# A change to a kernel

A Trainium2 kernel in Tile. Each change is traced through the code before it is run; then its result is given, and at the end why.

## The inputs

From the reference program:

~~~python
D_MODEL = 1024
BATCH = 1
SEQ = 1024
DEPTH = 1
GLA_HEADS = 4
GLA_DK = 64
GLA_DV = 128
GLA_KEY = GLA_HEADS * GLA_DK
GLA_VAL = GLA_HEADS * GLA_DV
GLA_RANK = 16
GLA_TAU = 16.0
GLA_CHUNK = 64
SGU_HEADS = 4
SGU_CHUNK = 128
SGU_W = 512
SGU_DH = SGU_W // SGU_HEADS
CONV_GROUPS = 4
CONV_W = 512
CONV_K = 3
N_BRANCH = 3
D_FF = 2816
FFN_CONV_K = 3
EPS = 1e-6
IN_SPLITS = (GLA_KEY, GLA_KEY, GLA_VAL, GLA_VAL, GLA_RANK, SGU_W, SGU_W, CONV_W, CONV_W, CONV_W, N_BRANCH * D_MODEL)
IN_COLS = 2 * GLA_KEY + 2 * GLA_VAL + GLA_RANK + 2 * SGU_W + 3 * CONV_W + N_BRANCH * D_MODEL
kernel_name = 'hybrid_gla_sgu_shortconv_convffn'
_first_inputs = setup_inputs
_narrow_inputs = setup_inputs
~~~

The reference program's inputs, by name, type and shape:

~~~text
x: float32 [1, 1024, 1024]
norm_mix: float32 [1, 1024]
w_in: float32 [1, 1024, 7184]
gla_w_alpha: float32 [1, 16, 256]
gla_b_alpha: float32 [1, 256]
gla_norm: float32 [1, 512]
gla_w_out: float32 [1, 512, 1024]
sgu_ln_g: float32 [1, 512]
sgu_ln_b: float32 [1, 512]
sgu_ws: float32 [1, 4, 128, 128]
sgu_bs: float32 [1, 4, 128]
sgu_w_out: float32 [1, 512, 1024]
conv_w: float32 [1, 3, 512]
conv_w_out: float32 [1, 512, 1024]
w_o: float32 [1, 1024, 1024]
norm_ffn: float32 [1, 1024]
ffn_w_up: float32 [1, 1024, 5632]
ffn_conv_w: float32 [1, 3, 5632]
ffn_conv_b: float32 [1, 5632]
ffn_w_down: float32 [1, 2816, 1024]
norm_final: float32 [1024]
~~~

## The kernel

This version passes the check below.

~~~python
from contextlib import ExitStack
import numpy as np
import concourse.bass as bass
import concourse.tile as tile
from concourse import mybir
from concourse._compat import with_exitstack
from concourse.masks import make_identity
F32 = mybir.dt.float32
F32R = mybir.dt.float32r
I32 = mybir.dt.int32
AF = mybir.ActivationFunctionType
ALU = mybir.AluOpType
P = 128
T = 1024
D = 1024
NK = D // P
NT = T // P
HALF = 512
D_FF = 2816
NF = D_FF // P
EPS = 1e-6
GROUPS = (6, 6, 6, 4)
C_Q, C_K, C_V, C_GO, C_AL, C_SU, C_SV, C_CB, C_CC, C_CX, C_GT = (
    0, 256, 512, 1024, 1536, 1552, 2064, 2576, 3088, 3600, 4112)
V_NM, V_NF, V_BA, V_GN, V_CW, V_FW, V_FB, V_N = 0, 8, 16, 18, 22, 34, 166, 210
def plan():
    names = ["wv0", "wv1", "wv2", "wv3"]
    names += ["cc0", "cx0", "cb0", "q0", "k0", "cc1", "cx1", "cb1", "q1", "k1",
              "cc2", "cx2", "cb2", "cc3", "cx3", "cb3"]
    def merge(b):
        r = []
        for dt in range(NK):
            r.append(f"gt{b}{dt}")
            if dt % 2 == 0:
                r.append(f"y{b}{dt}")
        return r
    names += merge(2) + [f"go{h}" for h in range(4)] + merge(0)
    names += ["sv0", "sv1", "sv2", "sv3"] + [f"su{h}" for h in range(4)] + merge(1)
    names += [f"wo{dt}" for dt in range(NK)]
    f0 = 0
    ups = []
    for gi, g in enumerate(GROUPS):
        ups.append([(f"fg{f}", f"fu{f}") for f in range(f0, f0 + g)])
        f0 += g
    for gi, g in enumerate(GROUPS):
        for f, pair in enumerate(ups[gi]):
            if gi == 0 or f > 0:
                names += list(pair)
        if gi + 1 < len(GROUPS):
            names += list(ups[gi + 1][0])
            names += [f"dn{gi}{dt}" for dt in range(NK)]
        else:
            names += [f"dr{f}" for f in range(f0 - g, f0)]
    return names
def width(name):
    if name.startswith("wv"):
        return 2 * 528
    if name.startswith("dn"):
        return GROUPS[int(name[2])] * P
    return 1024
def host_layout(inp):
    w_in = inp["w_in"][0]
    w_up = inp["ffn_w_up"][0]
    w_dn = inp["ffn_w_down"][0]
    outs = (inp["gla_w_out"][0], inp["sgu_w_out"][0], inp["conv_w_out"][0])
    cols = {"q": C_Q, "k": C_K, "go": C_GO, "su": C_SU, "cb": C_CB, "cc": C_CC, "cx": C_CX}
    def kt(w):
        n, c = w.shape
        return w.reshape(n // P, P, c).transpose(1, 0, 2).reshape(-1)
    starts = np.cumsum((0,) + GROUPS)
    parts = []
    for name in plan():
        if name[:2] == "wv":
            r = slice(256 * int(name[2]), 256 * int(name[2]) + 256)
            parts.append(kt(np.concatenate([w_in[r, C_AL:C_AL + 16], w_in[r, C_V:C_V + 512]], axis=1)))
        elif name[:2] == "sv":
            r = slice(256 * int(name[2]), 256 * int(name[2]) + 256)
            parts.append(kt(w_in[r, C_SV:C_SV + 512]))
        elif name[:2] == "gt":
            c = C_GT + int(name[2]) * D + int(name[3]) * P
            parts.append(kt(w_in[:, c:c + P]))
        elif name[:2] == "wo":
            c = int(name[2]) * P
            parts.append(kt(inp["w_o"][0][:, c:c + P]))
        elif name[:2] in ("fg", "fu"):
            c = int(name[2:]) * P + (D_FF if name[1] == "u" else 0)
            parts.append(kt(w_up[:, c:c + P]))
        elif name[:2] == "dn":
            g, c = int(name[2]), int(name[3]) * P
            parts.append(kt(w_dn[starts[g] * P:starts[g + 1] * P, c:c + P]))
        elif name[:2] == "dr":
            f = int(name[2:])
            parts.append(w_dn[f * P:f * P + P].reshape(-1))
        elif name[0] == "y":
            w = outs[int(name[1])]
            c = int(name[2]) * P
            parts.append(np.stack([w[:, c:c + P], w[:, c + P:c + 2 * P]])
                         .reshape(2, 4, P, P).transpose(2, 0, 1, 3).reshape(-1))
        else:
            h = int(name[-1])
            c = cols[name[:-1]] + h * P
            parts.append(kt(w_in[:, c:c + P]))
    wst = np.concatenate(parts)
    def pv(v):
        return v.reshape(-1, P).T
    fw, cw = inp["ffn_conv_w"][0], inp["conv_w"][0]
    vec = np.concatenate(
        [pv(inp["norm_mix"][0]), pv(inp["norm_ffn"][0]), pv(inp["gla_b_alpha"][0]), pv(inp["gla_norm"][0])]
        + [pv(cw[i]) for i in range(3)] + [pv(fw[i]) for i in range(3)] + [pv(inp["ffn_conv_b"][0])], axis=1)
    xt = inp["x"][0].reshape(NT, P, NK, P).transpose(0, 3, 2, 1)
    wst_t = inp["sgu_ws"][0].transpose(2, 0, 1)
    rows = np.concatenate([inp["sgu_ln_g"][0], inp["sgu_ln_b"][0], inp["sgu_bs"][0].reshape(-1), inp["norm_final"]])
    arr = {"wst": wst, "vec": vec, "xt": xt, "x": inp["x"][0], "ws": wst_t, "wal": inp["gla_w_alpha"][0], "rows": rows}
    return {k: np.ascontiguousarray(v) for k, v in arr.items()}
@with_exitstack
def trunk_kernel(ctx: ExitStack, tc: tile.TileContext, wst, vec, xt, x, ws, wal, rows, out):
    nc = tc.nc
    const = ctx.enter_context(tc.tile_pool(name="const", bufs=1))
    sm = ctx.enter_context(tc.tile_pool(name="sm", bufs=2))
    hpool = ctx.enter_context(tc.tile_pool(name="hpool", bufs=1))
    wpool = ctx.enter_context(tc.tile_pool(name="wpool", bufs=3))
    bpool = ctx.enter_context(tc.tile_pool(name="bpool", bufs=25))
    big = ctx.enter_context(tc.tile_pool(name="big", bufs=3, space=bass.MemoryType.PSUM))
    sml = ctx.enter_context(tc.tile_pool(name="sml", bufs=2, space=bass.MemoryType.PSUM))
    ctx.enter_context(tc.manual_schedule(engines={mybir.EngineType.SP}))
    def B(shape=(P, T), dt=F32, name="b"):
        return bpool.tile(list(shape), dt, name=name, tag="b")
    def PS():
        return big.tile([P, T], F32, name="ps", tag="ps")
    def PSS():
        return sml.tile([P, HALF], F32, name="pss", tag="pss")
    def f(ap):
        return ap.bitcast(F32)
    def mm(o, l, r, start, stop):
        nc.tensor.matmul(o, lhsT=l, rhs=r, start=start, stop=stop)
    names = plan()
    offs = {}
    o = 0
    for n in names:
        offs[n] = o
        o += P * width(n)
    shapes = {}
    ready = {}
    pos = [0]
    def prep_next():
        if pos[0] >= len(names):
            return
        n = names[pos[0]]
        pos[0] += 1
        w = width(n)
        raw = B((P, w), name="wbr") if n[:2] == "wv" else wpool.tile([P, w], F32, name="raw", tag="raw", bufs=2)
        nc.sync.dma_start(out=raw, in_=wst[offs[n]:offs[n] + P * w].rearrange("(p n) -> p n", p=P))
        if n[:2] in ("wv", "sv", "dr"):
            hi, lo = B((P, w), F32R, "wbh"), B((P, w), F32R, "wbl")
        else:
            hi = wpool.tile([P, w], F32R, name="whi", tag="whi")
            lo = wpool.tile([P, w], F32R, name="wlo", tag="wlo")
        nc.scalar.copy(hi, raw)
        eng = nc.vector if n in ("wv0", "wv2") else nc.gpsimd
        eng.tensor_tensor(lo, raw, f(hi), op=ALU.subtract)
        ready[n] = (hi, lo)
    def weights(n, ahead=2):
        i = names.index(n)
        while pos[0] < min(len(names), i + 1 + ahead):
            prep_next()
        return ready.pop(n)
    def kview(w, c=P):
        return tuple(t.rearrange("p (k c) -> p k c", c=c) for t in w)
    def dense(ps, w, mh, ml, halves=(0, 1), k0=0):
        hi, lo = w
        n = hi.shape[1]
        for k in range(n):
            for hf in halves:
                s = slice(hf * HALF, hf * HALF + HALF)
                mm(ps[:, s], hi[:, k], mh(k0 + k)[:, s], k == 0, False)
                mm(ps[:, s], hi[:, k], ml(k0 + k)[:, s], False, False)
                mm(ps[:, s], lo[:, k], mh(k0 + k)[:, s], False, k == n - 1)
    def split(t, eng=None):
        hi, lo = B(dt=F32R, name="hi"), B(dt=F32R, name="lo")
        nc.scalar.copy(hi, t)
        (eng or nc.vector).tensor_tensor(lo, t, f(hi), op=ALU.subtract)
        return hi, lo
    vecs = const.tile([P, V_N], F32, name="vecs")
    nc.sync.dma_start(out=vecs, in_=vec)
    eps = const.tile([P, 1], F32, name="eps")
    nc.vector.memset(eps, EPS)
    warm = const.tile([P, 1], F32, name="warm")
    nc.scalar.activation(warm, eps, AF.Sqrt)
    xps, xrows = [], []
    def load_x(c):
        xp = wpool.tile([P, NK, P], F32, name="xp", tag="wlo" if c % 2 else "whi")
        if c == 0:
            nc.sync.dma_start(out=xp[:, 0:4], in_=xt[c, :, 0:4])
            nc.sync.dma_start(out=xp[:, 4:8], in_=xt[c, :, 4:8])
        else:
            nc.sync.dma_start(out=xp, in_=xt[c])
        xps.append(xp)
    def load_rows(c):
        xr = B(name="xr")
        nc.sync.dma_start(out=xr, in_=x[c * P:c * P + P])
        xrows.append(xr)
    load_x(0)
    ident = const.tile([P, P], F32, name="ident")
    make_identity(nc, ident)
    ones = const.tile([P, P], F32, name="ones")
    nc.vector.memset(ones, 1.0)
    walpha = const.tile([16, 256], F32, name="walpha")
    mask = const.tile([P, P], F32, name="mask")
    nc.gpsimd.memset(mask, 1.0)
    nc.gpsimd.affine_select(mask, mask, pattern=[[1, P]], compare_op=ALU.is_ge, fill=0.0, base=0,
                            channel_multiplier=-1)
    nc.gpsimd.memset(mask[0:64, 64:128], 0.0)
    dec = const.tile([P, 2, 16], F32, name="dec")
    def col(i):
        return vecs[:, i:i + 1]
    h_hi = hpool.tile([P, NK, T], F32R, name="h_hi")
    h_lo = hpool.tile([P, NK, T], F32R, name="h_lo")
    rst = const.tile([P, NT], F32, name="rst")
    xhl = {}
    def scale_piece(c):
        xp = xps[c]
        eng = nc.vector if c < 2 else nc.gpsimd
        hi, lo = B((P, NK, P), F32R, "xgh"), B((P, NK, P), F32R, "xgl")
        parts = (slice(0, 4), slice(4, 8)) if c == 0 else (slice(0, 8),)
        for ks in parts:
            n = ks.stop - ks.start
            g = vecs[:, V_NM + ks.start:V_NM + ks.stop].unsqueeze(2).broadcast_to([P, n, P])
            eng.tensor_tensor(xp[:, ks], xp[:, ks], g, op=ALU.mult)
            nc.scalar.copy(hi[:, ks], xp[:, ks])
        for ks in parts:
            nc.vector.tensor_tensor(lo[:, ks], xp[:, ks], f(hi)[:, ks], op=ALU.subtract)
        xhl[c] = (xp, hi, lo)
    def rstd_of(rs, ps, n):
        nc.scalar.activation(rs, ps, AF.Sqrt, scale=1.0 / n, bias=eps)
        nc.vector.reciprocal(rs, rs)
    def spread(ps, j, r):
        mm(ps[:, j * P:j * P + P], r.broadcast_to([P, P]), ident, True, True)
    def rstd_piece(c):
        rs = rst[:, c:c + 1]
        nc.scalar.activation(xrows[c], xrows[c], AF.Square, accum_out=rs)
        rstd_of(rs, rs, D)
    spreads = {}
    def spread_piece(c):
        spreads[c] = PSS()
        spread(spreads[c], 0, rst[:, c:c + 1])
    def norm_piece(c):
        xg = xhl[c][0]
        cs = slice(c * P, c * P + P)
        ps = spreads.pop(c)
        nc.vector.tensor_tensor(xg, xg, ps[:, :P].unsqueeze(1).broadcast_to([P, NK, P]), op=ALU.mult)
        nc.scalar.copy(h_hi[:, :, cs], xg)
        nc.vector.tensor_tensor(h_lo[:, :, cs], xg, f(h_hi)[:, :, cs], op=ALU.subtract)
    def hh(k):
        return h_hi[:, k]
    def hl(k):
        return h_lo[:, k]
    vas = [B((P, 2, 528), name="va") for _ in range(4)]
    ET = mybir.EngineType
    ps = PSS()
    for _ in range(20):
        mm(ps[:, :P], ones, ones, True, True)
    with tc.manual_schedule(engines={ET.PE, ET.Activation, ET.DVE, ET.Pool}):
        scale_piece(0)
        wv = [kview(weights(f"wv{i}", 0), 528) for i in range(4)]
        load_rows(0)
        for c in (1, 2):
            load_x(c)
            load_rows(c)
        nc.sync.dma_start(out=walpha, in_=wal)
        scale_piece(1)
        rstd_piece(0)
        for c in range(NT):
            if c + 3 < NT:
                load_x(c + 3)
                load_rows(c + 3)
            _, xh, xl = xhl[c]
            ps = PS()
            for i, (q, part) in enumerate(((0, 0), (1, 0), (0, 1), (2, 0), (1, 1), (3, 0), (2, 1), (3, 1))):
                w = wv[q][part]
                for k in (2 * q, 2 * q + 1):
                    for o0, i0, n in ((0, 0, 272), (HALF, 272, 256)):
                        r = w[:, k % 2, i0:i0 + n]
                        mm(ps[:, o0:o0 + n], xh[:, k], r, i == 0 and k == 0, i == 7 and k == 7)
                        if part == 0:
                            mm(ps[:, o0:o0 + n], xl[:, k], r, False, False)
            spread_piece(c)
            if c + 2 < NT:
                scale_piece(c + 2)
            if c + 1 < NT:
                rstd_piece(c + 1)
            va = vas[c // 2]
            rs = rst[:, c:c + 1]
            nc.scalar.activation(va[:, c % 2, 0:272], ps[:, 0:272], AF.Copy, scale=rs)
            nc.scalar.activation(va[:, c % 2, 272:528], ps[:, HALF:HALF + 256], AF.Copy, scale=rs)
            norm_piece(c)
            if c > 4:
                prep_next()
    decays = {}
    def decay(p):
        ps = PS()
        for hf in range(2):
            s = slice(hf * HALF, hf * HALF + HALF)
            mm(ps[:, s], walpha[:, p * P:p * P + P], alrt[0:16, s], True, True)
        t1, t2 = B(name="t1"), B(name="t2")
        ba = col(V_BA + p)
        nc.scalar.activation(t2, ps, AF.Abs, bias=ba)
        nc.vector.tensor_scalar(t1, ps, ba, 0.0, op0=ALU.add, op1=ALU.min)
        nc.scalar.activation(t2, t2, AF.Exp, scale=-1.0)
        nc.scalar.activation(t2, t2, AF.Ln, bias=ones[:, 0:1])
        nc.vector.tensor_tensor(t1, t1, t2, op=ALU.subtract)
        reset = B(name="reset")
        nc.gpsimd.memset(reset, 1.0)
        nc.gpsimd.memset(reset.rearrange("p (n c) -> p n c", c=64)[:, :, 0:1], 0.0)
        b = B(name="cum")
        nc.vector.tensor_tensor_scan(b, reset, t1, 0.0, op0=ALU.mult, op1=ALU.add)
        b3 = b.rearrange("p (n c) -> p n c", c=64)
        ee = B(name="ee")
        nc.gpsimd.tensor_tensor(ee.rearrange("p (n c) -> p n c", c=64),
                                b3[:, :, 63:64].broadcast_to([P, 16, 64]), b3, op=ALU.subtract)
        nc.scalar.activation(dec[:, p], b3[:, :, 63], AF.Exp, scale=1.0 / 16.0)
        e1, e2 = B(name="e1"), B(name="e2")
        nc.scalar.activation(e1, b, AF.Exp, scale=1.0 / 16.0)
        nc.scalar.activation(e2, b, AF.Exp, scale=-1.0 / 16.0)
        nc.scalar.activation(ee, ee, AF.Exp, scale=1.0 / 16.0)
        decays[p] = (e1, e2, ee)
    qk = {}
    def qk_pair(p):
        e1, e2, ee = decays[p]
        w = kview(weights(f"q{p}"))
        ps = PS()
        dense(ps, w, hh, hl)
        nc.vector.scalar_tensor_tensor(e1, ps, 0.125, e1, op0=ALU.mult, op1=ALU.mult)
        w = kview(weights(f"k{p}"))
        ps = PS()
        dense(ps, w, hh, hl)
        nc.vector.tensor_tensor(e2, ps, e2, op=ALU.mult)
        nc.vector.tensor_tensor(ee, ps, ee, op=ALU.mult)
        qk[p] = (e1, e2, ee)
    ots = [None] * 4
    carry = {}
    def gla_unit(p, hf):
        q_t, k_t, k_e = qk[p]
        tk = [slice((hf * 4 + j) * P, (hf * 4 + j) * P + P) for j in range(4)]
        ps = PSS()
        for j in range(4):
            nc.tensor.transpose(out=ps[:, j * P:j * P + P], in_=k_e[:, tk[j]], identity=ident)
        kp = B((P, 4, P), name="kp")
        nc.scalar.copy(kp, ps.rearrange("p (j c) -> p j c", c=P))
        cps = [PSS(), PSS()]
        for j in range(4):
            c = hf * 4 + j
            va = vas[c // 2]
            for r in range(2):
                if c == 7 and r == 1:
                    continue
                rs = slice(r * 64, r * 64 + 64)
                for e in range(2):
                    h = p * 2 + e
                    mm(cps[r][e * 64:e * 64 + 64, j * P:j * P + P], kp[rs, j, e * 64:e * 64 + 64],
                       va[rs, c % 2, 16 + h * P:16 + h * P + P], True, True)
        st = carry.get(p)
        if st is None:
            st = B((P, 8, P), name="st")
        nx = B((P, 8, P), name="st") if hf == 0 else None
        for n in range(8):
            g = hf * 8 + n
            if g == 15:
                continue
            cs_ = cps[n % 2][:, (n // 2) * P:(n // 2) * P + P]
            dst = st[:, n + 1] if n < 7 else nx[:, 0]
            if g == 0:
                nc.vector.tensor_copy(dst, cs_)
            else:
                nc.vector.scalar_tensor_tensor(dst, st[:, n], dec[:, p, g:g + 1], cs_, op0=ALU.mult, op1=ALU.add)
        carry[p] = nx
        sps = [PSS(), PSS()]
        for j in range(4):
            for e in range(2):
                es = slice(e * 64, e * 64 + 64)
                mm(sps[e][:, j * P:j * P + P], k_t[es, tk[j]], q_t[es, tk[j]], True, True)
        scs = []
        for e in range(2):
            sc = B((P, 4, P), name="sc")
            nc.gpsimd.memset(sc, 0.0)
            nc.vector.copy_predicated(sc, mask.bitcast(I32).unsqueeze(1).broadcast_to([P, 4, P]),
                                      sps[e].rearrange("p (j c) -> p j c", c=P))
            scs.append(sc)
        for e in range(2):
            h = p * 2 + e
            es = slice(e * 64, e * 64 + 64)
            ps = PSS()
            for j in range(4):
                c = hf * 4 + j
                va = vas[c // 2]
                mm(ps[:, j * P:j * P + P], va[:, c % 2, 16 + h * P:16 + h * P + P], scs[e][:, j], True, False)
                for r in range(2):
                    if c == 0 and r == 0:
                        continue
                    n = 2 * j + r
                    mm(ps[:, n * 64:n * 64 + 64], st[es, n], q_t[es, c * P + r * 64:c * P + r * 64 + 64],
                       False, r == 1)
            if ots[h] is None:
                ots[h] = B(name="ot")
            nc.scalar.copy(ots[h][:, hf * HALF:hf * HALF + HALF], ps)
    yc = []
    cv = {}
    def conv_c(c):
        ps = PS()
        w = kview(weights(f"cc{c}"))
        dense(ps, w, hh, hl, halves=(0,))
        dense(ps, w, hh, hl, halves=(1,))
        cv[c] = B(name="cct")
        nc.scalar.copy(cv[c], ps)
    def conv_x(c):
        ps = PS()
        dense(ps, kview(weights(f"cx{c}")), hh, hl)
        z = B((P, T + 2), name="z")
        nc.gpsimd.memset(z[:, 0:2], 0.0)
        nc.vector.tensor_tensor(z[:, 2:T + 2], ps, cv[c], op=ALU.mult)
        y = B(name="y")
        nc.scalar.activation(y, z[:, 2:T + 2], AF.Identity, scale=col(V_CW + 8 + c))
        nc.vector.scalar_tensor_tensor(y, z[:, 1:T + 1], col(V_CW + 4 + c), y, op0=ALU.mult, op1=ALU.add)
        nc.vector.scalar_tensor_tensor(y, z[:, 0:T], col(V_CW + c), y, op0=ALU.mult, op1=ALU.add)
        cv[c] = y
    def conv_b(c):
        y = cv.pop(c)
        ps = PS()
        dense(ps, kview(weights(f"cb{c}")), hh, hl)
        nc.vector.tensor_tensor(y, ps, y, op=ALU.mult)
        yc.append(split(y))
    def conv(c):
        conv_c(c)
        conv_x(c)
        conv_b(c)
    conv_c(0)
    conv_x(0)
    alrt = B(name="alrt")
    for hf in range(2):
        ps = PSS()
        for j in range(4):
            c = hf * 4 + j
            nc.tensor.transpose(out=ps[0:16, j * P:j * P + P], in_=vas[c // 2][:, c % 2, 0:16], identity=ident)
        nc.scalar.copy(alrt[0:16, hf * HALF:hf * HALF + HALF], ps[0:16])
    decay(0)
    conv_b(0)
    qk_pair(0)
    gla_unit(0, 0)
    conv(1)
    gla_unit(0, 1)
    decay(1)
    qk_pair(1)
    gla_unit(1, 0)
    conv(2)
    gla_unit(1, 1)
    conv(3)
    ones_r = const.tile([P, P], F32R, name="ones_r")
    nc.vector.tensor_copy(ones_r, ones)
    def head_norm(h):
        sq = B(name="osq")
        nc.scalar.activation(sq, ots[h], AF.Square)
        hi, lo = split(sq)
        for hf in range(2):
            s = slice(hf * HALF, hf * HALF + HALF)
            ps = PSS()
            mm(ps, ones_r, hi[:, s], True, False)
            mm(ps, ones_r, lo[:, s], False, True)
            nc.scalar.activation(sq[:, s], ps, AF.Sqrt, scale=1.0 / P, bias=eps)
        nc.vector.reciprocal(sq, sq)
        nc.vector.scalar_tensor_tensor(ots[h], ots[h], col(V_GN + h), sq, op0=ALU.mult, op1=ALU.mult)
    for h in range(4):
        head_norm(h)
    merged = [None] * NK
    mhl = [None] * NK
    def merge(b, act):
        wy = None
        for dt in range(NK):
            ps = PS()
            dense(ps, kview(weights(f"gt{b}{dt}")), hh, hl)
            sg = B(name="sg")
            nc.scalar.activation(sg, ps, AF.Sigmoid)
            if dt % 2 == 0:
                wy = kview(weights(f"y{b}{dt}"))
            ps = PS()
            w = tuple(t[:, (dt % 2) * 4:(dt % 2) * 4 + 4] for t in wy)
            dense(ps, w, lambda k: act[k][0], lambda k: act[k][1])
            if b == 2:
                nc.vector.tensor_tensor(sg, ps, sg, op=ALU.mult)
                merged[dt] = sg
                continue
            nc.vector.tensor_tensor(sg, ps, sg, op=ALU.mult)
            m = merged[dt]
            if b == 0:
                nc.gpsimd.tensor_tensor(m, m, sg, op=ALU.add)
            else:
                nc.vector.tensor_tensor(m, m, sg, op=ALU.add)
                mhl[dt] = split(m)
    merge(2, yc)
    ya = []
    for h in range(4):
        ps = PS()
        dense(ps, kview(weights(f"go{h}")), hh, hl)
        sg = B(name="sgo")
        nc.scalar.activation(sg, ps, AF.Sigmoid)
        nc.vector.tensor_tensor(sg, ps, sg, op=ALU.mult)
        nc.vector.tensor_tensor(sg, sg, ots[h], op=ALU.mult)
        ya.append(split(sg))
    merge(0, ya)
    wsv = [kview(weights(f"sv{i}", 0), 512) for i in range(4)]
    lngb = B((P, 2, 512), name="lngb")
    nc.sync.dma_start(out=lngb.rearrange("p a c -> p (a c)"), in_=rows[0:1024].partition_broadcast(P))
    bst = B((P, 8, P), name="bst")
    nc.sync.dma_start(out=bst[:, 0:4].rearrange("p a c -> p (a c)"), in_=rows[1024:1536].partition_broadcast(P))
    nc.sync.dma_start(out=bst[:, 4:8], in_=ws)
    wsm = bst[:, 4:8]
    nc.gpsimd.affine_select(wsm, wsm, pattern=[[0, 4], [1, P]], compare_op=ALU.is_ge, fill=0.0, base=0,
                            channel_multiplier=-1)
    mvs = const.tile([P, NT, 2], F32, name="mvs")
    vns = [B((P, 2, 512), name="vn") for _ in range(4)]
    for c in range(NT):
        cs = slice(c * P, c * P + P)
        ps = PSS()
        for k in range(NK):
            hi, lo = wsv[k // 2]
            mm(ps, h_hi[:, k, cs], hi[:, k % 2], k == 0, False)
            mm(ps, h_hi[:, k, cs], lo[:, k % 2], False, False)
            mm(ps, h_lo[:, k, cs], hi[:, k % 2], False, k == NK - 1)
        vn = vns[c // 2][:, c % 2]
        nc.scalar.activation(vn, ps, AF.Gelu_apprx_tanh)
        st6 = sm.tile([P, 6], F32, name="st6")
        nc.vector.bn_stats(st6, vn)
        nc.vector.bn_aggr(mvs[:, c], st6)
    us = []
    for h in range(4):
        ps = PS()
        dense(ps, kview(weights(f"su{h}")), hh, hl)
        u = B(name="u")
        nc.scalar.activation(u, ps, AF.Gelu_apprx_tanh)
        us.append(u)
        if h == 0:
            rstd = const.tile([P, NT], F32, name="rstd")
            nc.scalar.activation(rstd, mvs[:, :, 1], AF.Sqrt, bias=eps)
            nc.vector.reciprocal(rstd, rstd)
            for c in range(NT):
                vn = vns[c // 2][:, c % 2]
                nc.vector.tensor_scalar(vn, vn, mvs[:, c, 0:1], rstd[:, c:c + 1], op0=ALU.subtract, op1=ALU.mult)
                nc.gpsimd.tensor_tensor(vn, vn, lngb[:, 0], op=ALU.mult)
                nc.gpsimd.tensor_tensor(vn, vn, lngb[:, 1], op=ALU.add)
    yb = []
    for h in range(4):
        ps = PS()
        for c in range(NT):
            mm(ps[:, c * P:c * P + P], vns[c // 2][:, c % 2, h * P:h * P + P], wsm[:, h], True, True)
        t = B(name="mx")
        nc.vector.tensor_tensor(t.rearrange("p (c t) -> p c t", t=P), ps.rearrange("p (c t) -> p c t", t=P),
                                bst[:, h].unsqueeze(1).broadcast_to([P, NT, P]), op=ALU.add)
        nc.vector.tensor_tensor(t, t, us[h], op=ALU.mult)
        yb.append(split(t))
    merge(1, yb)
    x2 = [None] * NK
    acc = B(name="acc")
    sums = [None, None]
    def wo_tile(dt, w, ps, halves):
        for hf in halves:
            dense(ps, w, lambda k: mhl[k][0], lambda k: mhl[k][1], halves=(hf,))
            s = slice(hf * HALF, hf * HALF + HALF)
            nc.vector.tensor_tensor(x2[dt][:, s], ps[:, s], x2[dt][:, s], op=ALU.add)
            if dt == 0:
                nc.scalar.activation(acc[:, s], x2[dt][:, s], AF.Square)
                continue
            sq = B((P, HALF), name="xsq")
            nc.scalar.activation(sq, x2[dt][:, s], AF.Square)
            eng = nc.gpsimd if dt < NK - 1 else nc.vector
            eng.tensor_tensor(acc[:, s], acc[:, s], sq, op=ALU.add)
            if dt == NK - 1:
                sums[hf] = PSS()
                for j in range(4):
                    mm(sums[hf][:, j * P:j * P + P], acc[:, hf * HALF + j * P:hf * HALF + j * P + P], ones, True, True)
    def load_x2(dt):
        x2[dt] = B(name="x2")
        nc.sync.dma_start(out=x2[dt].rearrange("p (c t) -> p c t", t=P), in_=xt[:, :, dt].rearrange("c p t -> p c t"))
    for dt in range(6):
        load_x2(dt)
        wo_tile(dt, kview(weights(f"wo{dt}")), PS(), (0, 1))
    load_x2(6)
    load_x2(7)
    w6, w7 = kview(weights("wo6")), kview(weights("wo7"))
    h_hi = hpool.tile([P, NK, T], F32R, name="h_hi")
    h_lo = hpool.tile([P, NK, T], F32R, name="h_lo")
    rst2 = const.tile([P, NT], F32, name="rst2")
    def norm_half(hf):
        s = slice(hf * HALF, hf * HALF + HALF)
        rs = rst2[:, hf * 4:hf * 4 + 4]
        rstd_of(rs, sums[hf].rearrange("p (j c) -> p j c", c=P)[:, :, 0], D)
        ps = PSS()
        for j in range(4):
            spread(ps, j, rst2[:, hf * 4 + j:hf * 4 + j + 1])
        for k in range(NK):
            t = B((P, HALF), name="h2")
            nc.vector.scalar_tensor_tensor(t, x2[k][:, s], col(V_NF + k), ps, op0=ALU.mult, op1=ALU.mult)
            nc.scalar.copy(h_hi[:, k, s], t)
            eng = nc.gpsimd if k % 2 else nc.vector
            eng.tensor_tensor(h_lo[:, k, s], t, f(h_hi)[:, k, s], op=ALU.subtract)
    p6, p7 = PS(), PS()
    wo_tile(6, w6, p6, (0,))
    wo_tile(7, w7, p7, (0,))
    wo_tile(6, w6, p6, (1,))
    norm_half(0)
    wo_tile(7, w7, p7, (1,))
    norm_half(1)
    def taps(ps, j):
        t = B(name="tap")
        nc.scalar.activation(t, ps, AF.Identity, scale=col(V_FW + 88 + j), bias=col(V_FB + j))
        nc.vector.scalar_tensor_tensor(t[:, 1:T], ps[:, 0:T - 1], col(V_FW + 44 + j), t[:, 1:T],
                                       op0=ALU.mult, op1=ALU.add)
        nc.vector.scalar_tensor_tensor(t[:, 2:T], ps[:, 0:T - 2], col(V_FW + j), t[:, 2:T],
                                       op0=ALU.mult, op1=ALU.add)
        return t
    act = {}
    def up_post(fi, pg, pu):
        tg = taps(pg, fi)
        nc.scalar.activation(tg, tg, AF.Silu)
        tu = taps(pu, NF + fi)
        nc.vector.tensor_tensor(tg, tg, tu, op=ALU.mult)
        act[fi] = split(tg)
    def up(fi):
        pg = PS()
        dense(pg, kview(weights(f"fg{fi}")), hh, hl)
        pu = PS()
        dense(pu, kview(weights(f"fu{fi}")), hh, hl)
        up_post(fi, pg, pu)
    wg0, wu0, wg1 = (kview(weights(n)) for n in ("fg0", "fu0", "fg1"))
    first = [PS(), PS(), PS()]
    for hf in range(2):
        for ps, w in zip(first, (wg0, wu0, wg1)):
            dense(ps, w, hh, hl, halves=(hf,))
    up_post(0, first[0], first[1])
    pu = PS()
    dense(pu, kview(weights("fu1")), hh, hl)
    up_post(1, first[2], pu)
    nfin = None
    f0 = 0
    for gi, g in enumerate(GROUPS):
        fs = list(range(f0, f0 + g))
        f0 += g
        for fi in fs:
            if fi not in act:
                up(fi)
        if gi + 1 < len(GROUPS):
            up(f0)
            for dt in range(NK):
                w = kview(weights(f"dn{gi}{dt}"))
                ps = PS()
                dense(ps, w, lambda k: act[fs[k]][0], lambda k: act[fs[k]][1])
                nc.vector.tensor_tensor(x2[dt], ps, x2[dt], op=ALU.add)
        else:
            wd = [weights(f"dr{fi}") for fi in fs]
            nfin = wpool.tile([P, D], F32, name="nfin", tag="wlo")
            nc.sync.dma_start(out=nfin, in_=rows[1536:2560].partition_broadcast(P))
            def tokens_major(c):
                ps = PS()
                for dt in range(NK):
                    nc.tensor.transpose(out=ps[:, dt * P:dt * P + P], in_=x2[dt][:, c * P:c * P + P], identity=ident)
                t = wpool.tile([P, D], F32, name="ot", tag="whi")
                nc.scalar.copy(t, ps)
                return t
            ot = tokens_major(0)
            for c in range(NT):
                cs = slice(c * P, c * P + P)
                ps = PS()
                fs_ = sm.tile([P, 4], F32, name="fss")
                sq = wpool.tile([P, D], F32, name="fsq", tag="raw", bufs=2)
                for hf in range(2):
                    s = slice(hf * HALF, hf * HALF + HALF)
                    for i, fi in enumerate(fs):
                        a, l = act[fi]
                        hi, lo = wd[i]
                        mm(ps[:, s], a[:, cs], hi[:, s], i == 0, False)
                        mm(ps[:, s], a[:, cs], lo[:, s], False, False)
                        mm(ps[:, s], l[:, cs], hi[:, s], False, i == g - 1)
                    nc.vector.tensor_tensor(ot[:, s], ps[:, s], ot[:, s], op=ALU.add)
                    nc.scalar.activation(sq[:, s], ot[:, s], AF.Square, accum_out=fs_[:, hf:hf + 1])
                    nc.vector.tensor_tensor(ot[:, s], ot[:, s], nfin[:, s], op=ALU.mult)
                nxt = tokens_major(c + 1) if c + 1 < NT else None
                nc.vector.tensor_tensor(fs_[:, 2:3], fs_[:, 0:1], fs_[:, 1:2], op=ALU.add)
                rstd_of(fs_[:, 2:3], fs_[:, 2:3], D)
                nc.scalar.activation(ot[:, 0:HALF], ot[:, 0:HALF], AF.Copy, scale=fs_[:, 2:3])
                nc.sync.dma_start(out=out[cs, 0:HALF], in_=ot[:, 0:HALF])
                nc.vector.tensor_scalar(ot[:, HALF:D], ot[:, HALF:D], fs_[:, 2:3], None, op0=ALU.mult)
                nc.sync.dma_start(out=out[cs, HALF:D], in_=ot[:, HALF:D])
                ot = nxt
_ORDER = ("wst", "vec", "xt", "x", "ws", "wal", "rows")
def kernel(**inputs):
    import concourse.bacc as _bacc
    import concourse.tile as _tile
    from concourse import mybir as _mybir
    from concourse.bass_utils import run_bass_kernel_spmd as _run
    laid = host_layout({k: np.asarray(v) for k, v in inputs.items()})
    nc = _bacc.Bacc("TRN2", target_bir_lowering=False, num_devices=1)
    arrays, args = {}, []
    for name in _ORDER:
        a = laid[name]
        arrays[f"in_{name}"] = a
        args.append(nc.dram_tensor(f"in_{name}", a.shape, _mybir.dt.from_np(a.dtype), kind="ExternalInput").ap())
    args.append(nc.dram_tensor("out_0", (T, D), _mybir.dt.float32, kind="ExternalOutput").ap())
    with _tile.TileContext(nc) as tc:
        trunk_kernel(tc, *args)
    r = _run(nc, [arrays], core_ids=[0])
    return r.results[0]["out_0"].reshape(1, T, D)
~~~

## The check

Each version is built for the chip and then run in the instruction-level simulator with its race detector on. The run must end, and the outputs must be finite and agree with the reference within bounds. A version can fail by a data race, a semaphore race, a deadlock, NaN or inf, wrong values, a read of memory that it has not written, or a refusal by the build. The simulator fills memory that was never written with NaN and refuses most reads of bytes that still belong to an earlier tile. Tile gives a tile its slot at its first write; tiles of one tag take their slots in the order in which the code first writes them, while other ready work may be reordered; a deadlock over slots is found when the kernel is built.

## Change 1, to the kernel above

~~~diff
--- before.py
+++ after.py
@@ -119,10 +119,10 @@
     sm = ctx.enter_context(tc.tile_pool(name="sm", bufs=2))
     hpool = ctx.enter_context(tc.tile_pool(name="hpool", bufs=1))
     wpool = ctx.enter_context(tc.tile_pool(name="wpool", bufs=3))
-    bpool = ctx.enter_context(tc.tile_pool(name="bpool", bufs=25))
+    bpool = ctx.enter_context(tc.tile_pool(name="bpool", bufs=24))
     big = ctx.enter_context(tc.tile_pool(name="big", bufs=3, space=bass.MemoryType.PSUM))
     sml = ctx.enter_context(tc.tile_pool(name="sml", bufs=2, space=bass.MemoryType.PSUM))
-    ctx.enter_context(tc.manual_schedule(engines={mybir.EngineType.SP}))
+    ctx.enter_context(tc.manual_schedule(engines={mybir.EngineType.SP, mybir.EngineType.PE}))
     def B(shape=(P, T), dt=F32, name="b"):
         return bpool.tile(list(shape), dt, name=name, tag="b")
     def PS():
@@ -166,6 +166,18 @@
         return ready.pop(n)
     def kview(w, c=P):
         return tuple(t.rearrange("p (k c) -> p k c", c=c) for t in w)
+    side = []
+    clock = [0]
+    def later(delay, step):
+        side.append((delay, step))
+    def tick():
+        clock[0] += 1
+        if side and clock[0] >= side[0][0]:
+            clock[0] = 0
+            side.pop(0)[1]()
+    def flush():
+        while side:
+            side.pop(0)[1]()
     def dense(ps, w, mh, ml, halves=(0, 1), k0=0):
         hi, lo = w
         n = hi.shape[1]
@@ -175,6 +187,7 @@
                 mm(ps[:, s], hi[:, k], mh(k0 + k)[:, s], k == 0, False)
                 mm(ps[:, s], hi[:, k], ml(k0 + k)[:, s], False, False)
                 mm(ps[:, s], lo[:, k], mh(k0 + k)[:, s], False, k == n - 1)
+            tick()
     def split(t, eng=None):
         hi, lo = B(dt=F32R, name="hi"), B(dt=F32R, name="lo")
         nc.scalar.copy(hi, t)
@@ -259,7 +272,7 @@
     ps = PSS()
     for _ in range(20):
         mm(ps[:, :P], ones, ones, True, True)
-    with tc.manual_schedule(engines={ET.PE, ET.Activation, ET.DVE, ET.Pool}):
+    with tc.manual_schedule(engines={ET.Activation, ET.DVE, ET.Pool}):
         scale_piece(0)
         wv = [kview(weights(f"wv{i}", 0), 528) for i in range(4)]
         load_rows(0)
@@ -267,8 +280,8 @@
             load_x(c)
             load_rows(c)
         nc.sync.dma_start(out=walpha, in_=wal)
+        rstd_piece(0)
         scale_piece(1)
-        rstd_piece(0)
         for c in range(NT):
             if c + 3 < NT:
                 load_x(c + 3)
@@ -341,51 +354,53 @@
     def gla_unit(p, hf):
         q_t, k_t, k_e = qk[p]
         tk = [slice((hf * 4 + j) * P, (hf * 4 + j) * P + P) for j in range(4)]
-        ps = PSS()
-        for j in range(4):
-            nc.tensor.transpose(out=ps[:, j * P:j * P + P], in_=k_e[:, tk[j]], identity=ident)
         kp = B((P, 4, P), name="kp")
-        nc.scalar.copy(kp, ps.rearrange("p (j c) -> p j c", c=P))
-        cps = [PSS(), PSS()]
-        for j in range(4):
-            c = hf * 4 + j
-            va = vas[c // 2]
-            for r in range(2):
-                if c == 7 and r == 1:
-                    continue
-                rs = slice(r * 64, r * 64 + 64)
-                for e in range(2):
-                    h = p * 2 + e
-                    mm(cps[r][e * 64:e * 64 + 64, j * P:j * P + P], kp[rs, j, e * 64:e * 64 + 64],
-                       va[rs, c % 2, 16 + h * P:16 + h * P + P], True, True)
-        st = carry.get(p)
-        if st is None:
-            st = B((P, 8, P), name="st")
-        nx = B((P, 8, P), name="st") if hf == 0 else None
-        for n in range(8):
-            g = hf * 8 + n
-            if g == 15:
-                continue
-            cs_ = cps[n % 2][:, (n // 2) * P:(n // 2) * P + P]
-            dst = st[:, n + 1] if n < 7 else nx[:, 0]
-            if g == 0:
-                nc.vector.tensor_copy(dst, cs_)
-            else:
-                nc.vector.scalar_tensor_tensor(dst, st[:, n], dec[:, p, g:g + 1], cs_, op0=ALU.mult, op1=ALU.add)
-        carry[p] = nx
-        sps = [PSS(), PSS()]
-        for j in range(4):
-            for e in range(2):
-                es = slice(e * 64, e * 64 + 64)
-                mm(sps[e][:, j * P:j * P + P], k_t[es, tk[j]], q_t[es, tk[j]], True, True)
-        scs = []
-        for e in range(2):
+        scs, sts = [], []
+        def keys():
+            ps = PSS()
+            for j in range(4):
+                nc.tensor.transpose(out=ps[:, j * P:j * P + P], in_=k_e[:, tk[j]], identity=ident)
+            nc.scalar.copy(kp, ps.rearrange("p (j c) -> p j c", c=P))
+        def scores(e):
+            es = slice(e * 64, e * 64 + 64)
+            ps = PSS()
+            for j in range(4):
+                mm(ps[:, j * P:j * P + P], k_t[es, tk[j]], q_t[es, tk[j]], True, True)
             sc = B((P, 4, P), name="sc")
             nc.gpsimd.memset(sc, 0.0)
             nc.vector.copy_predicated(sc, mask.bitcast(I32).unsqueeze(1).broadcast_to([P, 4, P]),
-                                      sps[e].rearrange("p (j c) -> p j c", c=P))
+                                      ps.rearrange("p (j c) -> p j c", c=P))
             scs.append(sc)
-        for e in range(2):
+        def states():
+            cps = [PSS(), PSS()]
+            for j in range(4):
+                c = hf * 4 + j
+                va = vas[c // 2]
+                for r in range(2):
+                    if c == 7 and r == 1:
+                        continue
+                    rs = slice(r * 64, r * 64 + 64)
+                    for e in range(2):
+                        h = p * 2 + e
+                        mm(cps[r][e * 64:e * 64 + 64, j * P:j * P + P], kp[rs, j, e * 64:e * 64 + 64],
+                           va[rs, c % 2, 16 + h * P:16 + h * P + P], True, True)
+            st = carry.get(p)
+            if st is None:
+                st = B((P, 8, P), name="st")
+            nx = B((P, 8, P), name="st") if hf == 0 else None
+            for n in range(8):
+                g = hf * 8 + n
+                if g == 15:
+                    continue
+                cs_ = cps[n % 2][:, (n // 2) * P:(n // 2) * P + P]
+                dst = st[:, n + 1] if n < 7 else nx[:, 0]
+                if g == 0:
+                    nc.vector.tensor_copy(dst, cs_)
+                else:
+                    nc.vector.scalar_tensor_tensor(dst, st[:, n], dec[:, p, g:g + 1], cs_, op0=ALU.mult, op1=ALU.add)
+            carry[p] = nx
+            sts.append(st)
+        def outputs(e):
             h = p * 2 + e
             es = slice(e * 64, e * 64 + 64)
             ps = PSS()
@@ -397,11 +412,17 @@
                     if c == 0 and r == 0:
                         continue
                     n = 2 * j + r
-                    mm(ps[:, n * 64:n * 64 + 64], st[es, n], q_t[es, c * P + r * 64:c * P + r * 64 + 64],
+                    mm(ps[:, n * 64:n * 64 + 64], sts[0][es, n], q_t[es, c * P + r * 64:c * P + r * 64 + 64],
                        False, r == 1)
             if ots[h] is None:
                 ots[h] = B(name="ot")
             nc.scalar.copy(ots[h][:, hf * HALF:hf * HALF + HALF], ps)
+        later(3, keys)
+        later(1, lambda: scores(0))
+        later(2, lambda: scores(1))
+        later(2, states)
+        later(5, lambda: outputs(0))
+        later(2, lambda: outputs(1))
     yc = []
     cv = {}
     def conv_c(c):
@@ -432,48 +453,52 @@
         conv_c(c)
         conv_x(c)
         conv_b(c)
-    conv_c(0)
-    conv_x(0)
-    alrt = B(name="alrt")
-    for hf in range(2):
+    def alr_half(hf):
         ps = PSS()
         for j in range(4):
             c = hf * 4 + j
             nc.tensor.transpose(out=ps[0:16, j * P:j * P + P], in_=vas[c // 2][:, c % 2, 0:16], identity=ident)
         nc.scalar.copy(alrt[0:16, hf * HALF:hf * HALF + HALF], ps[0:16])
-    decay(0)
-    conv_b(0)
+    alrt = B(name="alrt")
+    later(2, lambda: alr_half(0))
+    later(2, lambda: alr_half(1))
+    later(4, lambda: decay(0))
+    conv(0)
     qk_pair(0)
     gla_unit(0, 0)
+    later(0, lambda: decay(1))
     conv(1)
     gla_unit(0, 1)
-    decay(1)
     qk_pair(1)
     gla_unit(1, 0)
     conv(2)
     gla_unit(1, 1)
     conv(3)
+    flush()
     ones_r = const.tile([P, P], F32R, name="ones_r")
     nc.vector.tensor_copy(ones_r, ones)
     def head_norm(h):
         sq = B(name="osq")
         nc.scalar.activation(sq, ots[h], AF.Square)
         hi, lo = split(sq)
-        for hf in range(2):
+        def means(hf):
             s = slice(hf * HALF, hf * HALF + HALF)
             ps = PSS()
             mm(ps, ones_r, hi[:, s], True, False)
             mm(ps, ones_r, lo[:, s], False, True)
             nc.scalar.activation(sq[:, s], ps, AF.Sqrt, scale=1.0 / P, bias=eps)
-        nc.vector.reciprocal(sq, sq)
-        nc.vector.scalar_tensor_tensor(ots[h], ots[h], col(V_GN + h), sq, op0=ALU.mult, op1=ALU.mult)
-    for h in range(4):
-        head_norm(h)
+            if hf == 1:
+                nc.vector.reciprocal(sq, sq)
+                nc.vector.scalar_tensor_tensor(ots[h], ots[h], col(V_GN + h), sq, op0=ALU.mult, op1=ALU.mult)
+        later(5, lambda: means(0))
+        later(1, lambda: means(1))
     merged = [None] * NK
     mhl = [None] * NK
     def merge(b, act):
         wy = None
         for dt in range(NK):
+            if b == 2 and dt < 4:
+                head_norm(dt)
             ps = PS()
             dense(ps, kview(weights(f"gt{b}{dt}")), hh, hl)
             sg = B(name="sg")
@@ -558,23 +583,18 @@
     merge(1, yb)
     x2 = [None] * NK
     acc = B(name="acc")
-    sums = [None, None]
     def wo_tile(dt, w, ps, halves):
+        dense(ps, w, lambda k: mhl[k][0], lambda k: mhl[k][1], halves=halves)
         for hf in halves:
-            dense(ps, w, lambda k: mhl[k][0], lambda k: mhl[k][1], halves=(hf,))
             s = slice(hf * HALF, hf * HALF + HALF)
             nc.vector.tensor_tensor(x2[dt][:, s], ps[:, s], x2[dt][:, s], op=ALU.add)
             if dt == 0:
                 nc.scalar.activation(acc[:, s], x2[dt][:, s], AF.Square)
                 continue
-            sq = B((P, HALF), name="xsq")
+            sq = sm.tile([P, HALF], F32, name="xsq", tag="half")
             nc.scalar.activation(sq, x2[dt][:, s], AF.Square)
-            eng = nc.gpsimd if dt < NK - 1 else nc.vector
+            eng = nc.gpsimd if dt < NK - 2 else nc.vector
             eng.tensor_tensor(acc[:, s], acc[:, s], sq, op=ALU.add)
-            if dt == NK - 1:
-                sums[hf] = PSS()
-                for j in range(4):
-                    mm(sums[hf][:, j * P:j * P + P], acc[:, hf * HALF + j * P:hf * HALF + j * P + P], ones, True, True)
     def load_x2(dt):
         x2[dt] = B(name="x2")
         nc.sync.dma_start(out=x2[dt].rearrange("p (c t) -> p c t", t=P), in_=xt[:, :, dt].rearrange("c p t -> p c t"))
@@ -587,15 +607,18 @@
     h_hi = hpool.tile([P, NK, T], F32R, name="h_hi")
     h_lo = hpool.tile([P, NK, T], F32R, name="h_lo")
     rst2 = const.tile([P, NT], F32, name="rst2")
+    def norm_sums(hf):
+        ps = PSS()
+        for j in range(4):
+            mm(ps[:, j * P:j * P + P], acc[:, hf * HALF + j * P:hf * HALF + j * P + P], ones, True, True)
+        rstd_of(rst2[:, hf * 4:hf * 4 + 4], ps.rearrange("p (j c) -> p j c", c=P)[:, :, 0], D)
     def norm_half(hf):
         s = slice(hf * HALF, hf * HALF + HALF)
-        rs = rst2[:, hf * 4:hf * 4 + 4]
-        rstd_of(rs, sums[hf].rearrange("p (j c) -> p j c", c=P)[:, :, 0], D)
         ps = PSS()
         for j in range(4):
             spread(ps, j, rst2[:, hf * 4 + j:hf * 4 + j + 1])
         for k in range(NK):
-            t = B((P, HALF), name="h2")
+            t = sm.tile([P, HALF], F32, name="h2", tag="half")
             nc.vector.scalar_tensor_tensor(t, x2[k][:, s], col(V_NF + k), ps, op0=ALU.mult, op1=ALU.mult)
             nc.scalar.copy(h_hi[:, k, s], t)
             eng = nc.gpsimd if k % 2 else nc.vector
@@ -603,10 +626,13 @@
     p6, p7 = PS(), PS()
     wo_tile(6, w6, p6, (0,))
     wo_tile(7, w7, p7, (0,))
+    later(5, lambda: norm_sums(0))
+    later(3, lambda: norm_half(0))
     wo_tile(6, w6, p6, (1,))
-    norm_half(0)
     wo_tile(7, w7, p7, (1,))
-    norm_half(1)
+    flush()
+    later(5, lambda: norm_sums(1))
+    later(3, lambda: norm_half(1))
     def taps(ps, j):
         t = B(name="tap")
         nc.scalar.activation(t, ps, AF.Identity, scale=col(V_FW + 88 + j), bias=col(V_FB + j))
~~~

### Trace

1. The diff, hunk by hunk.
- `bpool` goes from 25 to 24 slots of tag "b"; PE joins SP in the outer `manual_schedule`, for the whole kernel.
- `side`, `clock`, `later`, `tick`, `flush` are added; `dense` calls `tick()` after each k.
- The first phase drops PE from its inner set and swaps `rstd_piece(0)` with `scale_piece(1)`.
- `gla_unit` becomes six queued steps using two `pss` slots.
- The alpha transposes, `decay(0)` and `decay(1)` are queued.
- `head_norm` queues `means(0)` and `means(1)`, and moves into `merge(2, ...)`.
- `wo_tile` computes its halves in one `dense`; `xsq` moves to `sm` tag "half"; `sums` goes.
- `norm_sums` is split from `norm_half`; `h2` moves to "half"; both are queued around the last `wo` tiles and the first `fg`/`fu` tiles.

2. Space. The widest "b" tile is `2 * 528` fp32, or 4224 bytes. One slot fewer saves 4224 bytes, and "half" adds 2 x 2048 = 4096. The pools do not grow.

3. First phase. Does `rstd_piece(0)` read `xrows[0]` before it is loaded? `load_rows(0)` stands above it, and only `scale_piece(1)` changes sides; the two touch different tiles. Closed.

4. Queue trips. `clock` starts at 0. In `conv_c(0)`, two `dense` calls give 16 ticks: `alr_half(0)` at tick 2, `alr_half(1)` at 4, `decay(0)` at 8. `qk_pair(0)` then finds `decays[0]`. `tick` also counts while `side` is empty, so `clock` stands at 24 after `conv(0)` and 40 after `qk_pair(0)`. In `conv(1)`, keys runs at tick 1, scores at 2 and 4, states at 6, outputs at 11 and 13, and `decay(1)` at 14, all inside `conv_c(1)`. `qk_pair(1)` finds `decays[1]`. Its 16 ticks carry `gla_unit(0, 1)`, and `carry[0]` is set by then. FIFO order also puts `sts.append(st)` before `sts[0]` is read. No name is missing.

5. PSUM. Can a queued step disturb an open accumulation? The Trainium skill's PSUM page says `first_mm` clears bits over its own 2 KiB bank and written quadrants. `dense` writes a `big` tile and the queued GLA steps write `sml` tiles, in other banks; `decay` takes a separate two-bank `big` tile, with at most two such tiles open. In `outputs`, each j finishes its additions before the next start in that bank. `scores(e)` uses one row half per tile, and `states` gives each row half its own `cps[r]`. Closed.

6. "b" slots up to the merge. After `conv(3)`: `yc` 8 and `ots` 4, so 12. Merge 2 ends at 20. The `sv` loop holds merged 8, sv 8, `lngb`, `bst` and `vns` 4, so 22. Merge 1 starts with merged 8 and `yb` 8, so 16, and each trip nets one more. At dt=6 the start is 22; `sg` makes 23 and is released; `hi` makes 23 and `lo` 24; the old m goes, leaving 23. At dt=7 `sg` makes 24, before the last read of `yb`. The limit of 24 is met exactly, so these places build.

7. Head norms. `ots[h]` is normalised in `means(1)`. Each merge trip has 8 + 4 = 12 ticks, against at most 6 needed, so head 3 is finished in trip 3, before `ya` reads it. Closed.

8. "b" slots in the `wo` phase. `mhl` holds 8 pairs, 16 tiles, and every `wo_tile` reads all of them: `dense(ps, w, lambda k: mhl[k][0], lambda k: mhl[k][1], halves=halves)`. `acc = B(name="acc")` is one more. After dt=5, `x2[0..5]` makes 23. `load_x2(6)` makes 24. `load_x2(7)` needs a 25th. The `x2` tiles live on into the norm and the FFN, and `acc` until both `norm_sums`. Moving `xsq` and `h2` out of "b" removes neither `acc`, an `x2` nor an `mhl` tile.

9. Does something release a slot for `x2[7]` in time? Only an `mhl` tile can go, and the last read of any `mhl[k]` is in `wo_tile(7, w7, p7, (1,))`. Overshoot alone need not be fatal: the earlier version needed these 25 plus `xsq`, a 26th of 25, and escaped because PE was free there to run both second-half `dense` calls, which need only `mhl`, `w6`/`w7` and `p6`/`p7`, ahead of stalled work. The question is whether PE can still do that.

10. PE order now. PE is in the outer `manual_schedule`, so it follows code order: wo6 half 0, wo7 half 0, wo6 half 1 with queued steps inside, wo7 half 1. `clock` has run since the head norms, so `later(5, lambda: norm_sums(0))` fires at the first tick of wo6 half 1; with a zeroed clock it would fire at tick 5, still inside that `dense`. Its matmuls `mm(ps[:, j * P:j * P + P], acc[:, ...], ones, True, True)` read `acc` half 0, whose last write is the add from `wo_tile(7, w7, p7, (0,))`. That add takes `sq` from `x2[7][:, s]`, which comes from `nc.vector.tensor_tensor(x2[dt][:, s], ps[:, s], x2[dt][:, s], op=ALU.add)` and so needs the DMA of `load_x2(7)`.

11. The cycle: the DMA into `x2[7]` waits for a "b" slot; the slot waits for the last `mhl` reads in wo7 half 1; those stand on PE behind the `norm_sums(0)` matmuls; those wait for `acc`, hence for `x2[7]`. Could a weight load break it? `w7` was prepared by `weights("wo5")`, so it is not an edge of the cycle and cannot loosen it. Could "b" tiles be released by part? The first `mhl` release still follows a wo7 half 1 matmul. No exit appears.

12. Later places. `norm_half(0)` fires at tick 4 of wo6 half 1. `norm_sums(1)` and `norm_half(1)` fire at ticks 1 and 4 of the first `fg0` half 0 `dense`, before any read of `h_hi` half 1. The new h tiles would be written before being read. These close but lie beyond the cycle.

13. Weighing. Queue order, PSUM banks and names hold, and the merge fits in exactly 24. The certain fault is 25 live "b" tiles in 24 slots, with PE held to code order and `norm_sums(0)` ahead of the only matmuls that release a slot. Slots are resolved at build, so the forecast is a deadlock found there, before any value is computed.

Verdict before the run: it deadlocks (chance of passing: 4 in 100).

### Result

The version deadlocked.

~~~text
DeadlockException: Deadlock detected!
Tile x2_5425 (needed by I-5426, InstDMACopy from kernel.py::600) is waiting for a slot of tag 'b' of pool 'bpool' (bufs=24); all of that tag's slots are held by acc_5036, hi_4398, hi_4486, hi_4580, hi_4668, hi_4762, hi_4850, hi_4944, hi_5032, lo_4399, lo_4487, lo_4581, lo_4669, lo_4763, lo_4851, lo_4945, lo_5033, x2_5037, x2_5098, x2_5163, x2_5228, x2_5293, x2_5358, x2_5423.
If the tiles on a line above must be live at the same time, raise bufs= for their tag or give some of them another tag.
  line 731, in kernel: with _tile.TileContext(nc) as tc:
~~~

## Trying a fix

Steps 8 to 11 found this fault. The message's holders are `acc_5036`, eight `hi`, eight `lo` and seven `x2`: all 24 slots. `x2_5425` is `x2[7]`, the 25th. Moving only `acc` out of "b" leaves 16 + 8 = 24 and keeps `norm_sums(0)` queued early.

~~~diff
--- before.py
+++ after.py
@@ -583,5 +583,5 @@
     merge(1, yb)
     x2 = [None] * NK
-    acc = B(name="acc")
+    acc = const.tile([P, T], F32, name="acc")
     def wo_tile(dt, w, ps, halves):
         dense(ps, w, lambda k: mhl[k][0], lambda k: mhl[k][1], halves=halves)
~~~

`x2[7]` takes the 24th slot, so its DMA no longer waits for the last `wo7` matmuls. The FFN's last group needs 8 `x2`, 8 `act` and 8 `dr` tiles, again exactly 24. The main risk is space: `bpool` 101376, `hpool` 65536, `wpool` 32768, `const` about 8384 and `sm` about 4224 bytes total 212288 of roughly 212992 usable, leaving about 700. A queued norm step might also hide a second fault. Chance of passing: 84 in 100.

The patched version passed the check.

The run confirms that with `acc` outside "b" the build finds no deadlock and the outputs agree with the reference; the patched version was not run on a chip. The patch cures the fault for the check: the cycle is gone and every queued step keeps its place. It gives up 4096 bytes of `const`, held for the whole kernel. The byte total and the exact fit in the FFN were not tested separately.

## Why change 1 failed

The deciding rule comes from the message and the given slot rule: a tile takes its slot at first write, and a slot comes back only after its tile's last use, here the last read. The kernel before the change had 25 slots and left PE unpinned in this phase; only its first phase pinned PE. That this free order let its 26th demand, `xsq`, through is likely, not run.

On a chip. The build stops while the instructions are being ordered, so no program exists and nothing reaches a chip.

The trace in hindsight. The forecast was right. Steps 8, 10 and 11 decided it and hold: the count, the pinned PE order and the cycle they close. The holder list confirms step 8 tile by tile. Step 6's exact fit is consistent with the build getting as far as I-5426. Step 9's account of how the earlier kernel passed rests on inference about the scheduler, and the result does not test it. The queue timings of steps 4, 7 and 12 recount correctly, and the patched version leaves them unchanged.

To carry over. When a change cuts a tag's `bufs` or pins an engine to code order, count the tiles live at the widest point and check whether the instructions that free a slot stand behind one that needs the tile still waiting for it.
